# A change to a kernel

A Trainium2 kernel in raw Bass. Each change is traced through the code before it is run; then its result is given, and at the end why.

## The inputs

From the reference program:

~~~python
D_MODEL = 1024
BATCH = 1
SEQ = 512
DEPTH = 1
EPS = 1e-6
ROPE_THETA = 10000.0
NEG_INF = -1e30
SWA_HEADS = 8
SWA_KV_HEADS = 2
SWA_GROUP = SWA_HEADS // SWA_KV_HEADS
SWA_HEAD_DIM = 64
SWA_WINDOW = 128
SWA_BLOCK = 128
MLA_HEADS = 8
MLA_Q_RANK = 256
MLA_KV_RANK = 128
MLA_NOPE_DIM = 64
MLA_ROPE_DIM = 32
MLA_V_DIM = 64
MLA_QK_DIM = MLA_NOPE_DIM + MLA_ROPE_DIM
MLA_Q_BLOCK = 128
SWA_WIDTH = SWA_HEADS * SWA_HEAD_DIM
MLA_WIDTH = MLA_HEADS * MLA_V_DIM
MIX_WIDTH = SWA_WIDTH + MLA_WIDTH
IN_SIZES = (SWA_HEADS * SWA_HEAD_DIM,
            SWA_KV_HEADS * SWA_HEAD_DIM,
            SWA_KV_HEADS * SWA_HEAD_DIM,
            MLA_Q_RANK,
            MLA_KV_RANK,
            MLA_ROPE_DIM)
IN_WIDTH = int(sum(IN_SIZES))
IN_SPLITS = tuple(int(v) for v in np.cumsum(IN_SIZES)[:-1])
PEER_HEADS = 8
PEER_N_KEYS = 128
PEER_EXPERTS = PEER_N_KEYS * PEER_N_KEYS
PEER_QUERY_DIM = 256
PEER_HALF_DIM = PEER_QUERY_DIM // 2
PEER_TOPK = 16
PEER_TOKEN_BLOCK = 128
def setup_inputs(seed=0):
    out = dict(first_inputs(seed))
    for name, value in second_inputs(seed + 1).items():
        if name != "x":
            out[name + "_2"] = value
    return out
def setup_inputs(seed=0):
    import zlib
    import numpy as np
    out = dict(_drawn_inputs(seed))
    spreads = {}
    factors = {'b_ada': 2.761,
     'swa_sink': 8.0,
     'mla_q_norm': 8.0,
     'mla_kv_norm': 4.559,
     'out_norm_swa': 11.55,
     'out_norm_mla': 4.627,
     'final_norm': 2.718,
     'q_norm_g_2': 8.0,
     'k_norm_g_2': 8.0,
     'pool_b_2': 6.041,
     'pool_scale_2': 10.798,
     'norm2_g_2': 5.328}
    for name, (base, spread) in spreads.items():
        noise = np.random.default_rng([zlib.crc32(name.encode()), seed]).standard_normal(out[name].shape)
        drawn = base * np.exp(spread * noise) if base else spread * noise
        out[name] = __import__('jax').numpy.asarray(drawn.astype(out[name].dtype))
    for name, factor in factors.items():
        out[name] = (out[name] * factor).astype(out[name].dtype)
    return out
~~~

## The kernel

This version passes the check below. Parts that the changes do not touch are left out, as marked.

~~~python
from contextlib import ExitStack
import concourse.bass as bass
import numpy as np
from concourse import mybir
F32 = mybir.dt.float32
F32R = mybir.dt.float32r
U32 = mybir.dt.uint32
ALU = mybir.AluOpType
ACT = mybir.ActivationFunctionType
AX_X = mybir.AxisListType.X
P = 128
TOK = 512
# ... lines 13 to 20 left out
NH = 8
# ... lines 22 to 27 left out
TOPK = 16
NKEYS = 128
NPART = 16
# ... lines 31 to 34 left out
    pe.matmul(out, w_hi, x_hi, start=start, stop=False)
    pe.matmul(out, w_hi, x_lo, start=False, stop=False)
    return pe.matmul(out, w_lo, x_hi, start=False, stop=stop)
# ... lines 38 to 42 left out
        self.R, self.Q = raw_slots, split_slots
# ... lines 44 to 57 left out
        for n, (kind, _, _) in enumerate(items):
# ... lines 59 to 61 left out
    def loads(self, sp, first=0, last=None):
# ... lines 63 to 97 left out
        w_hi, w_lo = st.weights(s, k * P, k * P + P)
        mm = three_pass(pe, out, w_hi, w_lo, x_hi[:, k, :], x_lo[:, k, :], k == 0, k == nk - 1)
# ... lines 100 to 110 left out
class Norms:
    def __init__(self, ctx, nc, tag, bank, sq=None, rstd=None):
        self.sq = sq if sq is not None else ctx.enter_context(nc.sbuf_tensor(tag + "_sq", [P, 2, TOK], F32))
# ... lines 114 to 116 left out
        self.summed = nc.alloc_semaphore(tag + "_summed")
# ... lines 118 to 120 left out
    def squares(self, act, first, sources, ready=None):
# ... lines 122 to 155 left out
class Normed:
    def __init__(self, ctx, nc, tag, x=None, full=None):
        self.x = x if x is not None else ctx.enter_context(nc.sbuf_tensor(tag + "_x", [P, 2, TOK], F32))
        self.full = full if full is not None else ctx.enter_context(nc.sbuf_tensor(tag + "_full", [P, 2, TOK], F32))
# ... lines 160 to 187 left out
    def act(self, act, first, hi, blocks, shift=None):
# ... lines 189 to 195 left out
    def dve_scaled(self, dve, x, rstd, gain, shift, hi, lo):
        def rest(k):
            dve.wait_ge(self.hi_done, k + 1)
            full = self.full[:, k % 2, :]
            if shift is None:
                ins = dve.tensor_tensor(lo[:, k, :], full, hi[:, k, :].bitcast(F32), ALU.subtract)
            else:
                ins = dve.scalar_tensor_tensor(out=lo[:, k, :], in0=full, scalar=shift(k), in1=hi[:, k, :].bitcast(F32),
# ... lines 204 to 220 left out
        self.done = nc.alloc_semaphore(tag + "_done")
# ... lines 222 to 230 left out
    def dve(self, dve, n, out, C, S, ready, value, rows=slice(0, P)):
# ... lines 232 to 247 left out
        first, second = slice(0, HD), slice(HD, P)
# ... lines 249 to 252 left out
class Attention:
    LAG = 2
    def __init__(self, ctx, nc, tag, ps, units, ident, prob, probT, masked, outs, sinks):
        self.units, self.ident, self.outs, self.sinks = units, ident, outs, sinks
        self.prob, self.probT, self.masked = prob, probT, masked
        self.S = [ps[:, b, :] for b in (0, 1, 7)]
        self.PT = [ps[:, 2, :], ps[:, 3, :]]
        self.O = [ps[:, 4, :], ps[:, 5, :]]
        sb = lambda n, s: ctx.enter_context(nc.sbuf_tensor(f"{tag}_{n}", s, F32))
        sem = lambda n: nc.alloc_semaphore(f"{tag}_{n}")
# ... lines 263 to 265 left out
        self.bias_done, self.exp_done, self.turned = sem("bias_done"), sem("exp_done"), sem("turned")
# ... lines 267 to 388 left out
        self.banks, self.ident = banks, ident
        self.turned = nc.alloc_semaphore(tag + "_turned")
# ... lines 391 to 422 left out
def mixer1(nc, ps, xT, cols, mod, ident, ones, col, modc, xT_d, cols_d, sink_d, tabs_d, w_ada_d, w_in_d, w_q_up_d,
           w_kv_up_d, w_out_d):
    ADA_A = 2 * KD
    QLAT, KVLAT, KROPE, K, Q0, V, UPQ, UPK, UPV, OUT = 0, 2, 3, 4, 5, 9, 10, 18, 22, 26
# ... lines 427 to 435 left out
    with nc.cleanup_on_exit(), ExitStack() as ctx:
        sb = lambda n, s, d=F32: ctx.enter_context(nc.sbuf_tensor("a_" + n, s, d))
        sem = lambda n: nc.alloc_semaphore("a_" + n)
# ... lines 439 to 443 left out
        turn = Turn(ctx, nc, "a_turn", [ps[:, 2, :], ps[:, 3, :]], ident[:])
# ... lines 445 to 465 left out
        mod_step, kept, shared, ss_ready, ss_step = sem("mod_step"), sem("kept"), sem("shared"), sem("ss_ready"), sem("ss_step")
        root_done, scaled, added = sem("root_done"), sem("scaled"), sem("added")
# ... lines 468 to 482 left out
        with nc.Block() as block:
# ... lines 484 to 515 left out
            def _(pe):
                def ada(m):
# ... lines 518 to 524 left out
                    for k in range(KD):
                        mm = pe.matmul(ps[:, 6, m:m + 1], stream.raw[:, n % stream.R, k * P:k * P + P], cact[:, k:k + 1],
# ... lines 527 to 552 left out
                for j in range(2, 10):
                    if j == V:
                        out = bank(j)
                        pe.wait_ge(stream.lo_ready, j + 1)
                        for t in range(TT):
                            for k in range(KD):
                                w_hi, w_lo = stream.weights(j, k * P, k * P + P)
                                mm = three_pass(pe, out[:, t * P:t * P + P], in_hi[:, k, t * P:t * P + P],
# ... lines 561 to 573 left out
                for h in range(NH):
# ... lines 575 to 578 left out
                    for k in range(2):
                        a = (h % 4) * 2 * P + k * P
                        w_hi, w_lo = stream.weights(s, a, a + P)
                        mm = three_pass(pe, out, w_hi, w_lo, latn_hi[:, k, :], latn_lo[:, k, :], k == 0, k == 1)
# ... lines 583 to 586 left out
                for i in range(4):
                    j = UPK + i
                    w_hi, w_lo = stream.weights(12, i * P, i * P + P)
# ... lines 590 to 592 left out
                for t in range(TT):
                    j = UPV + t
                    w_hi, w_lo = stream.weights(12, TOK, 2 * TOK)
# ... lines 596 to 672 left out
            def _(dve):
# ... lines 674 to 723 left out
                for i in range(2 * TT):
                    o = o_tok[:, i // TT, i % TT, :]
                    dve.tensor_scalar(o, o, ss[:, i:i + 1], None, ALU.mult).then_inc(scaled, 1)
                stream.split_lo(dve, OUT_SLOT)
                stream.split_lo(dve, OUT_SLOT + 1)
                for n in range(KD):
                    turn.dve(dve, n, in_lo[:, n, :], in_hi[:, n, :], col("out_norm", n))
                for m in range(KD):
                    if m:
                        stream.split_lo(dve, OUT_SLOT + m - 1 + stream.Q)
                    dve.wait_ge(projected, OUT + m + 1)
                    dve.scalar_tensor_tensor(out=xT[:, m, :], in0=ps[:, m % 2, :], scalar=modc(2, m), in1=xT[:, m, :],
# ... lines 736 to 742 stand in the diff
        ps = ctx.enter_context(nc.psum_tensor("ps", [P, 8, TOK], F32))
        xT = ctx.enter_context(nc.sbuf_tensor("xT", [P, KD, TOK], F32))
        cols = ctx.enter_context(nc.sbuf_tensor("cols", [P, NCOLS], F32))
        mod = ctx.enter_context(nc.sbuf_tensor("mod", [P, 48], F32))
        ident = ctx.enter_context(nc.sbuf_tensor("ident", [P, P], F32))
        ones = ctx.enter_context(nc.sbuf_tensor("ones", [P, P], F32))
        def col(name, k=0):
            return cols[:, COLS[name] + k:COLS[name] + k + 1]
        def modc(part, k):
# ... lines 752 to 778 stand in the diff
        sb = lambda n, s, d=F32: ctx.enter_context(nc.sbuf_tensor("p_" + n, s, d))
        sem = lambda n: nc.alloc_semaphore("p_" + n)
        h_hi, h_lo = sb("h_hi", [P, KD, TOK], F32R), sb("h_lo", [P, KD, TOK], F32R)
        raw, hi, lo = sb("raw", [P, 4, SLOT]), sb("hi", [P, Q, SLOT], F32R), sb("lo", [P, Q, SLOT], F32R)
# ... lines 783 to 786 left out
        hot_j = hot[:, 2:4].rearrange("p a b (c n) -> p (a b) c n", c=BATCH)
        big = sb("big", [P, 4, 4 * TOK])
        keys = big[:, 0].rearrange("p (n k) -> p n k", n=NPART)
        cand = big[:, 1, 0:NH * NCAND].rearrange("p (h k) -> p h k", h=NH)
        cand_rest = big[:, 2, 0:NH * NCAND].rearrange("p (h k) -> p h k", h=NH)
        pick = big[:, 3].rearrange("p (s k) -> p s k", k=TOPK)
        even = big[:].rearrange("p a n -> p (a n)")
# ... lines 794 to 799 stand in the diff
        full = sb("full", [P, 2, TOK])
        top = full[:].rearrange("p b (t n a) -> p (b t) n a", n=NPART, a=TOPK)
        y_tok = sb("y_tok", [P, D])
        topi = y_tok[:].bitcast(U32).rearrange("p (t n a) -> p t n a", t=TT, n=NPART)
        topf = sb("topf", [P, TT, NPART, TOPK])
        best = sb("best", [P, TT, NH, TOPK])
        pos = sb("pos", [P, NH * TOPK], U32)
        part, partf = sb("part", [P, 4, NH * TOPK], U32), sb("partf", [P, 4, NH * TOPK])
        second = sb("second", [P, NH * TOPK])
# ... lines 809 to 821 stand in the diff
        hi_ready, lo_ready, projected, kept = sem("hi_ready"), sem("lo_ready"), sem("projected"), sem("kept")
        keys_in, scored, picked, step = sem("keys_in"), sem("scored"), sem("picked"), sem("step")
        iota_done, less_done, exp_done, tok_done, turned, laid = (sem("iota_done"), sem("less_done"), sem("exp_done"),
                                                                sem("tok_done"), sem("turned"), sem("laid"))
# ... lines 826 to 832 stand in the diff
        g_in, a_in = [sem("g_in0"), sem("g_in1")], [sem("a_in0"), sem("a_in1")]
        full_done, w_hi_done, w_done, mixed, summed_y = sem("full_done"), sem("w_hi_done"), sem("w_done"), sem("mixed"), sem("summed_y")
        fin_added, fin_done = sem("fin_added"), sem("fin_done")
        out_norms = Norms(ctx, nc, "p_out", ps[:, 2, :], hot[:, 0], hot[:, 1])
        PICKS = 5 * TT
        U0, V0 = NPART, BLOCKS
        ORDER = [2, 3, 4, 5, 6, 7, 0, 1]
        BEHIND = 5
        def batches(p):
            return range(p * B_LAP // (2 * PER_LAP), (p + 1) * B_LAP // (2 * PER_LAP))
        with nc.Block() as block:
            @block.sync
            def _(sp):
# ... lines 846 to 867 stand in the diff
                sp.dma_start(keys, keys_d).then_inc(keys_in, 16)
                for n in range(4, NPART):
                    sp.wait_ge(lo_ready, n - 3)
                    sp.dma_start(raw[:, n % 4, :], w_query_d[n]).then_inc(landed[n % 4], 16)
                for t in range(8):
# ... lines 873 to 935 stand in the diff
                    if s >= AHEAD:
                        pool.wait_ge(slot_done, s - AHEAD + 1)
                    pool.indirect_dma_start(rows[:, s % AHEAD, :], None, v_rows,
                                            bass.IndirectOffsetOnAxis(ap=v_row[:, s:s + 1], axis=0)).then_inc(row_in[s % AHEAD], 16)
                def fetch_cell(s):
                    pool.indirect_dma_start(slot_w[:, s:s + 1], None, a_cells,
# ... lines 942 to 955 stand in the diff
                    pool.wait_ge(a_stored[b], 32 * (TILES // 2))
                for s in range(2 * FETCH):
                    fetch_cell(s)
                for s in range(AHEAD, PICKED):
                    fetch_row(s)
                    if s - AHEAD + 2 * FETCH < PICKED:
                        fetch_cell(s - AHEAD + 2 * FETCH)
            @block.tensor
            def _(pe):
                def block_of(n, r, out, between=None):
                    pe.wait_ge(lo_ready, n + 1)
                    for k in range(KD):
                        s = slice(k * P, k * P + P)
                        mm = three_pass(pe, out, hi[:, r % 2, s], lo[:, r % 2, s], h_hi[:, k, :], h_lo[:, k, :], k == 0, k == KD - 1)
# ... lines 970 to 972 left out
                def scores(n):
# ... lines 974 to 976 left out
                    for t in range(TT):
                        mm = pe.matmul(ps[:, 2 + n % 2, t * NKEYS:(t + 1) * NKEYS], q[:, n % 2, t * P:t * P + P],
# ... lines 979 to 983 left out
                def gate(B, b):
                    pe.wait_ge(hot_done, B + 1)
                    pe.wait_ge(evicted, B + 1)
                    for c in range(BATCH):
                        mm = pe.matmul(ps[:, 2 + b % 4, c * NKEYS:(c + 1) * NKEYS], hot_i[:, b % HOT_FREE, c, :], hot_j[:, b % HOT_FREE, c, :],
                                       start=True, stop=True)
                    mm.then_inc(used, 1)
                def down(v, r, start=False, stop=False):
                    pe.wait_ge(lo_ready, v + (V0 + 1))
                    pe.wait_ge(w_done, v + 1)
                    for m in ORDER:
# ... lines 995 to 997 left out
                        mm = three_pass(pe, ps[:, m, 0:DTOK], hi[:, r % 2, s], lo[:, r % 2, s], w_hi[:, r % 2, :], w_lo[:, r % 2, :], start, stop)
# ... lines 999 to 1010 left out
                for n in range(2, NPART):
                    pe.wait_ge(kept, n - 1)
                    block_of(n, n, ps[:, n % 2, :])
                    scores(n - 1)
                scores(NPART - 1)
                with pe.Fori(0, (FIRST - 2) // 2) as i:
                    for r in range(2):
# ... lines 1018 to 1026 stand in the diff
                with pe.Fori(0, LAPS) as i:
                    for t in range(PER_LAP):
                        def gates(p):
                            for b in batches(p):
                                gate(B_LAP * i + b, b)
                        tile(PER_LAP * i + (U0 + FIRST + t), t, lambda: gates(2 * t))
                        gates(2 * t + 1)
# ... lines 1034 to 1040 stand in the diff
                    for t in range(4):
                        down(4 * i + t, t)
                for v in range(TILES - 4, TILES):
                    down(v, v, stop=v == TILES - 1)
# ... lines 1045 to 1047 left out
            def _(act):
                def split(n, r, landings):
                    act.wait_ge(landed[r], landings)
                    act.wait_ge(projected, n - 1)
                    act.activation(hi[:, r % 2, :], raw[:, r, :], ACT.Copy).then_inc(hi_ready, 1)
                def gelu(n, r, stored):
                    act.wait_ge(projected, n + 1)
                    if stored is not None:
                        act.wait_ge(a_stored[r % 2], stored)
                    act.activation(q[:, r % 2, :], ps[:, r % 2, :], ACT.Gelu).then_inc(kept, 1)
                def evict(B, b):
                    act.wait_ge(used, B + (HOT_FREE + 1))
# ... lines 1060 to 1065 stand in the diff
                    act.activation(hi[:, r % 2, :], raw[:, r, :], ACT.Copy).then_inc(hi_ready, 1)
                for n in range(Q):
                    act.wait_ge(landed[n], 16)
                    act.activation(hi[:, n, :], raw[:, n, :], ACT.Copy).then_inc(hi_ready, 1)
                norms.load_root(act, ones)
                norms.root(act, 0)
                normed.act(act, 0, h_hi, KD, lambda k: modc(3, k))
                for n in range(NPART):
# ... lines 1074 to 1076 left out
                    act.activation(q[:, n % 2, :], ps[:, n % 2, :], ACT.Copy).then_inc(kept, 1)
                    split(n + Q, (n + Q) % 4, 16 * ((n + Q) // 4 + 1))
                EXP_AT = FIRST - 4
                act.sem_inc(evicted, BANK_FREE)
                for t in range(2):
                    act.wait_ge(scored, NPART - 1 + t)
                    split(U0 + t + Q, t + Q, 16 * ((U0 + t + Q) // 4 + 1))
                    gelu(U0 + t, t, None)
                for t in range(2, FIRST):
                    split(U0 + t + Q, (t + Q) % 4, 16 * ((U0 + t + Q) // 4 + 1))
                    gelu(U0 + t, t, 32 * (t // 2))
                    if t == EXP_AT:
                        act.wait_ge(less_done, 1)
                        act.activation(best[:], best[:], ACT.Exp).then_inc(exp_done, 1)
# ... lines 1091 to 1097 stand in the diff
                            for b in batches(p):
                                if b % B_SUB == 0 and not first:
                                    act.wait_ge(g_stored[b // B_SUB], 16 * i)
                                evict(B_LAP * i + b, b)
                        n = PER_LAP * i + (U0 + FIRST + t)
                        gates(2 * t)
# ... lines 1104 to 1111 stand in the diff
                        split(4 * i + (U0 + r + Q), (r + Q) % 4, 16 * i + 16 * ((U0 + r + Q) // 4 + 1))
                        gelu(4 * i + (U0 + r), r, 64 * i + 32 * (r // 2))
                def weights_hi(v, r, first=False):
                    act.wait_ge(full_done, v + 1)
                    if not first:
                        act.wait_ge(mixed, v - 1)
                    act.activation(w_hi[:, r % 2, :], full[:, r % 2, 0:DTOK], ACT.Copy).then_inc(w_hi_done, 1)
                for v in range(2):
                    weights_hi(v, v, True)
# ... lines 1121 to 1137 stand in the diff
            def _(dve):
                steps = [0]
                def link(ins):
                    steps[0] += 1
                    ins.then_inc(step, 1)
                    dve.wait_ge(step, steps[0])
                def rest_of(n, r):
                    dve.wait_ge(hi_ready, n + 1)
                    dve.tensor_tensor(lo[:, r % 2, :], raw[:, r, :], hi[:, r % 2, :].bitcast(F32), ALU.subtract).then_inc(lo_ready, 1)
# ... lines 1147 to 1152 left out
                for n in range(NPART):
                    dve.wait_ge(scored, n + 1)
                    S = [ps[:, 2 + n % 2, t * NKEYS:(t + 1) * NKEYS] for t in range(TT)]
                    done = PICKS * n
                    for t in range(TT):
                        dve.max(top[:, t, n, 0:8], S[t]).then_inc(picked, 1)
                    dve.wait_ge(picked, done + TT)
# ... lines 1160 to 1162 left out
                    dve.wait_ge(picked, done + 3 * TT)
                    for t in range(TT):
                        dve.max(top[:, t, n, 8:16], rest[:, t, :]).then_inc(picked, 1)
                    dve.wait_ge(picked, done + 4 * TT)
# ... lines 1167 to 1173 stand in the diff
                    base, a0 = 0, 0
                    for na, nb in NARROW:
                        shape = [P, NH, na, nb]
                        last = dve.tensor_tensor(cand[:, :, base:base + na * nb].rearrange("p h (a b) -> p h a b", a=na),
                                                 halves[:, :, 0, a0:a0 + na].unsqueeze(3).broadcast_to(shape),
                                                 halves[:, :, 1, 0:nb].unsqueeze(2).broadcast_to(shape), ALU.add)
                        base, a0 = base + na * nb, a0 + na
# ... lines 1181 to 1205 left out
                    for s in range(2):
# ... lines 1207 to 1215 left out
                        else:
                            ins.then_inc(tok_done, 1)
                            dve.wait_ge(tok_done, s + 1)
                groups = best[:].rearrange("p t h k -> p (t h) k")
                shape = [P, TT * NH, TOPK]
                link(dve.tensor_copy(total[:], groups[:, :, 0]))
                dve.tensor_tensor(groups, groups, total[:].unsqueeze(2).broadcast_to(shape), ALU.subtract).then_inc(less_done, 1)
                dve.wait_ge(exp_done, 1)
                link(dve.reduce_sum(total[:], groups, AX_X))
# ... lines 1225 to 1230 stand in the diff
                link(dve.scalar_tensor_tensor(out=partf[:, 1, :], in0=j_of, scalar=float(NKEYS), in1=i_of, op0=ALU.mult, op1=ALU.add))
                link(dve.tensor_scalar(partf[:, 1, :], partf[:, 1, :], float(P), lane[:, 0:1], ALU.mult, ALU.add))
                dve.tensor_copy(a_cell[:], partf[:, 1, :]).then_inc(named, 1)
                shape4 = [P, BATCH, NKEYS]
                wanted = names[:].unsqueeze(1).broadcast_to(shape4)
                def hots(B, b):
                    def of(x):
                        return choice[x][:, bass.ds(B * BATCH, BATCH)].unsqueeze(2).broadcast_to(shape4)
                    dve.wait_ge(used, B + 1)
# ... lines 1240 to 1242 left out
                    dve.tensor_tensor(hot_j[:, b % HOT_FREE], hot_j[:, b % HOT_FREE], of(2), ALU.mult).then_inc(hot_done, 1)
                dve.wait_ge(lo_ready, U0 + FIRST)
                dve.wait_ge(laid, 3)
# ... lines 1246 to 1249 left out
                def lap(i, last=False):
                    for t in range(PER_LAP):
                        rest_of(PER_LAP * i + (U0 + FIRST + t + Q), (t + Q) % 4)
                        for p in (2 * t, 2 * t + 1):
# ... lines 1254 to 1289 stand in the diff
                        a = slice(s, s + FETCH)
                        dve.wait_ge(cell_in[k], 16 * FETCH)
                        dve.tensor_tensor(slot_w[:, a], slot_w[:, a], g_of[:, a], ALU.mult).then_inc(slot_ready, 1)
                        dve.wait_ge(slot_ready, k + 1)
# ... lines 1294 to 1296 left out
                    else:
                        dve.wait_ge(slot_done, s)
                        ins = dve.scalar_tensor_tensor(out=y_tok[:], in0=rows[:, s % AHEAD, :], scalar=slot_w[:, s:s + 1], in1=y_tok[:],
                                                       op0=ALU.mult, op1=ALU.add)
                    ins.then_inc(slot_done, 1)
                weigh(0)
# ... lines 1303 to 1309 stand in the diff
                            slot(s)
                for c, m in enumerate(ORDER):
                    dve.wait_ge(summed_y, c + 1)
                    dve.scalar_tensor_tensor(out=xT[:, m, :], in0=ps[:, m, :], scalar=modc(5, m), in1=xT[:, m, :],
                                             op0=ALU.mult, op1=ALU.add).then_inc(fin_added, 1)
                out_norms.inverse(dve, 0, KD, D)
                dve.wait_ge(out_norms.rstd_ready, 1)
                for m in range(KD):
                    dve.scalar_tensor_tensor(out=xT[:, m, :], in0=xT[:, m, :], scalar=col("final_norm", m),
                                             in1=out_norms.rstd[:, 0, :], op0=ALU.mult, op1=ALU.mult).then_inc(fin_done, 1)
def mixer2(nc, ps, xT, ident, ones, col, tabs_d, w_in2_d, pool_w_d, w_out2_d):
    K, Q0, V, U0, POOL, OUT = 0, 1, 5, 6, 10, 14
# ... lines 1322 to 1325 left out
    PAD = max(POOL_WINDOWS) // 2
    LONG = TOK + 2 * PAD
    with nc.cleanup_on_exit(), ExitStack() as ctx:
        sb = lambda n, s, d=F32: ctx.enter_context(nc.sbuf_tensor("b_" + n, s, d))
        sem = lambda n: nc.alloc_semaphore("b_" + n)
# ... lines 1331 to 1335 left out
        turn = Turn(ctx, nc, "b_turn", [ps[:, 2, :], ps[:, 3, :]], ident[:])
# ... lines 1337 to 1346 left out
        loaded, kept, head_normed, padded, pool_step = sem("loaded"), sem("kept"), sem("head_normed"), sem("padded"), sem("pool_step")
        pool_done, pool_hi_done, pool_lo_done = sem("pool_done"), sem("pool_hi_done"), sem("pool_lo_done")
        mix_full, mix_hi, mix_lo, added = sem("mix_full"), sem("mix_hi"), sem("mix_lo"), sem("added")
# ... lines 1350 to 1361 left out
        with nc.Block() as block:
# ... lines 1363 to 1370 left out
            def _(pe):
# ... lines 1372 to 1381 left out
                for j in range(2, 10):
                    pe.wait_ge(kept, j - 1)
                    if j == V:
                        pe.wait_ge(stream.lo_ready, j + 1)
                        for t in range(TT):
                            for k in range(KD):
                                w_hi, w_lo = stream.weights(j, k * P, k * P + P)
                                mm = three_pass(pe, ps[:, j % 2, t * P:t * P + P], in_hi[:, k, t * P:t * P + P],
# ... lines 1390 to 1399 left out
                for g in range(4):
# ... lines 1401 to 1406 left out
                    w_hi, w_lo = stream.weights(10, g * P, g * P + P)
# ... lines 1408 to 1421 left out
            def _(pool):
                pool.memset(u[:], 0.0).then_inc(padded, 1)
                steps = 0
                for g, w in enumerate(POOL_WINDOWS):
# ... lines 1426 to 1434 left out
                    first = PAD - w // 2
# ... lines 1436 to 1532 left out
def swiglu(nc, ps, xT, ones, col, w_gu_d, w_down_d, out_d):
# ... lines 1534 to 1537 left out
    with nc.cleanup_on_exit(), ExitStack() as ctx:
        sb = lambda n, s, d=F32: ctx.enter_context(nc.sbuf_tensor("f_" + n, s, d))
        sem = lambda n: nc.alloc_semaphore("f_" + n)
# ... lines 1541 to 1545 left out
        silu, full = norms.sq, normed.full
        landed = [sem(f"landed{i}") for i in range(RAW)]
        hi_ready, lo_ready, projected = sem("hi_ready"), sem("lo_ready"), sem("projected")
        silu_done, full_done, act_hi_done, act_lo_done = sem("silu_done"), sem("full_done"), sem("act_hi_done"), sem("act_lo_done")
        summed, added, stored = sem("summed"), sem("added"), sem("stored")
# ... lines 1551 to 1685 left out
    C, S = rotation_tables(HD, pos, None)
    put("C_swa", np.tile(C, (2, 1)))
    put("S_swa", np.tile(S, (2, 1)))
    C, S = rotation_tables(ROPE_D, pos, None)
# ... lines 1690 to 1701 left out
def blocks_of(w):
    K, M = w.shape
# ... lines 1704 to 1736 left out
        "xT": x, "cols": cols, "sink": np.tile(a["swa_sink"][0][None, :], (P, 1)), "tabs": shape_tables(),
# ... lines 1738 to 1759 left out
~~~

## The check

Each version is built for the chip and then run in the instruction-level simulator with its race detector on. The run must end, and the outputs must be finite and agree with the reference within bounds. A version can fail by a data race, a semaphore race, a deadlock, NaN or inf, wrong values, a read of memory that it has not written, or a refusal by the build. The simulator fills memory that was never written with NaN and refuses most reads of bytes that still belong to an earlier tile. The race detector takes semaphore waits and drains, with what follows from them, as order. Queue order serves between TensorE's matmuls and transposes, except in the row-tile case below; on another engine it does not order a compute instruction's write after an earlier compute instruction's read, whatever the distance. It also counts as data races, when nothing orders them, two engines on one PSUM bank and 32-partition quadrant, reads included; two matmuls from different row tiles of one tiling mode into one bank and quadrant; and two Pool instructions in which different Q7 cores both read or both write the same 16 partitions, the cores being counted from each operand's start partition. A wait on an engine's compute instruction covers its earlier compute instructions. Most reads of SBUF or PSUM bytes last written under another tensor's name are refused, padding included.

## Change 1, to the kernel above

~~~diff
--- before.py
+++ after.py
@@ -736,7 +736,8 @@
                                              op0=ALU.mult, op1=ALU.add).then_inc(added, 1)
 def program(nc, xT_d, cols_d, sink_d, tabs_d, w_ada_d, w_in_d, w_q_up_d, w_kv_up_d, w_out_d, w_query_d, keys_d,
             U_d, V_d, w_in2_d, pool_w_d, w_out2_d, w_gu_d, w_down_d, out_d):
-    G_d = nc.dram_tensor("gates", (P, 3 * P // 32, NKEYS * 32), F32, kind="Internal").ap()
+    G_d = nc.dram_tensor("gates", (P, NKEYS, 2 * P), F32, kind="Internal").ap()
+    G_turned_d = nc.dram_tensor("turned_gates", (P, P // 32, NKEYS * 32), F32, kind="Internal").ap()
     A_d = nc.dram_tensor("activations", (P, NKEYS, 3 * P), F32, kind="Internal").ap()
     S_d = nc.dram_tensor("slot_activations", (NKEYS, P, P), F32, kind="Internal").ap()
     with ExitStack() as ctx:
@@ -752,27 +753,29 @@
             return mod[:, part * KD + k:part * KD + k + 1]
         mixer1(nc, ps, xT, cols, mod, ident, ones, col, modc, xT_d, cols_d, sink_d, tabs_d, w_ada_d, w_in_d, w_q_up_d,
                w_kv_up_d, w_out_d)
-        peer(nc, ps, xT, ident, ones, col, modc, w_query_d, keys_d, U_d, V_d, G_d, A_d, S_d)
+        peer(nc, ps, xT, ident, ones, col, modc, w_query_d, keys_d, U_d, V_d, G_d, G_turned_d, A_d, S_d)
         mixer2(nc, ps, xT, ident, ones, col, tabs_d, w_in2_d, pool_w_d, w_out2_d)
         swiglu(nc, ps, xT, ones, col, w_gu_d, w_down_d, out_d)
-def peer(nc, ps, xT, ident, ones, col, modc, w_query_d, keys_d, U_d, V_d, G_d, A_d, S_d):
+def peer(nc, ps, xT, ident, ones, col, modc, w_query_d, keys_d, U_d, V_d, G_d, G_turned_d, A_d, S_d):
     TILES, Q = NKEYS, 2
-    FIRST, MIDDLE, WEIGHED = 28, 48, 80
+    FIRST, MIDDLE = 28, 16
     DT = TT - 1
     DTOK = DT * P
+    ST = DT - 1
+    STOK = ST * P
     PICKED = NH * TOPK
     BATCH, SUB = 4, 32
-    LAPS, PER_LAP = 6, MIDDLE // 6
-    B_LAP = DTOK // BATCH // LAPS
+    LAPS, PER_LAP = 2, MIDDLE // 2
+    B_LAP = P // BATCH // LAPS
     B_SUB = SUB // BATCH
-    SUBS = DTOK // SUB
+    SUBS = P // SUB
     GT = 8
     GROUPS = TILES // GT
     BLOCKS = NPART + TILES
     AHEAD = 8
     SLOT_TILE = [8 + s * 118 // PICKED for s in range(PICKED)]
     FETCH = 16
-    assert FIRST + MIDDLE < WEIGHED and PER_LAP % 4 == 0 and B_LAP == 2 * B_SUB
+    assert PER_LAP % 4 == 0 and B_LAP == 2 * B_SUB and TILES // GT == NPART
     NARROW = (4, TOPK), (TOPK - 4, 4)
     NCAND = 4 * TOPK + (TOPK - 4) * 4
     with nc.cleanup_on_exit(), ExitStack() as ctx:
@@ -794,6 +797,7 @@
         odd_G = h_hi[:].bitcast(F32).rearrange("p k n -> p (k n)")
         odd_A = h_lo[:].bitcast(F32).rearrange("p k n -> p (k n)")
         G = [even[:, 0:GT * DTOK], odd_G[:, 0:GT * DTOK]]
+        G_scattered, G_turned = [g[:, 0:GT * STOK] for g in G], [g[:, GT * STOK:] for g in G]
         act_in = [even[:, GT * DTOK:2 * GT * DTOK], odd_A[:, 0:GT * DTOK]]
         q = sb("q", [P, 2, TOK])
         rest = sb("rest", [P, TT, NKEYS])
@@ -809,13 +813,14 @@
         total = sb("total", [P, TT * NH])
         tok = sb("tok", [P, 3, TT, NH * TOPK])
         iota, names = sb("iota", [P, TOPK]), sb("names", [P, NKEYS])
-        choice = [sb(n, [P, DTOK]) for n in ("choice_i", "choice_j", "choice_g")]
+        choice = [sb(n, [P, P]) for n in ("choice_i", "choice_j", "choice_g")]
         dense = sb("dense", [P, 2, NKEYS, SUB])
         flat = dense[:].rearrange("p b j c -> p (b j c)")
         rows = flat.rearrange("p (r d) -> p r d", d=D)
-        G_up = [flat[:, b * GT * DTOK:(b + 1) * GT * DTOK] for b in range(2)]
+        zeros = flat[:, 0:GT * STOK]
         w_hi, w_lo = sb("w_hi", [P, 2, DTOK], F32R), sb("w_lo", [P, 2, DTOK], F32R)
-        lane = sb("lane", [P, 1])
+        lane = sb("lane", [P, ST])
+        g_cell = sb("g_cell", [P, ST, PICKED], U32)
         v_row, a_cell = sb("v_row", [P, PICKED], U32), sb("a_cell", [P, PICKED], U32)
         slot_w = sb("slot_w", [P, PICKED])
         landed = [sem(f"landed{r}") for r in range(4)]
@@ -826,7 +831,7 @@
         a_stored, g_stored = [sem("a_stored0"), sem("a_stored1")], [sem("g_stored0"), sem("g_stored1")]
         eq_done, hot_done, used, evicted = sem("eq_done"), sem("hot_done"), sem("used"), sem("evicted")
         HOT_FREE, BANK_FREE = 4, 4
-        gates_up, weighed = [sem("gates_up0"), sem("gates_up1")], sem("weighed")
+        zero_made, zeroed, added = sem("zero_made"), sem("zeroed"), [sem(f"added{t}") for t in range(ST)]
         named, row_in = sem("named"), [sem(f"row_in{r}") for r in range(AHEAD)]
         cell_in = [sem(f"cell_in{g}") for g in range(PICKED // FETCH)]
         slot_ready, slot_done = sem("slot_ready"), sem("slot_done")
@@ -846,22 +851,19 @@
                 def u_load(n, tile, r):
                     sp.wait_ge(lo_ready, n - 3)
                     sp.dma_start(raw[:, r, :], U_d[bass.ds(tile, 1)].rearrange("o p n -> p (o n)")).then_inc(landed[r], 16)
-                def spill(tile, e, upto=None):
-                    if upto is None:
-                        sp.wait_ge(kept, tile + (U0 + 1))
-                    else:
-                        sp.wait_ge(weighed, upto)
+                def spill(tile, e):
+                    sp.wait_ge(kept, tile + (U0 + 1))
                     sp.dma_start(A_d[:, bass.ds(tile, 1), :].rearrange("p o n -> p (o n)"), q[:, e, 0:DTOK]).then_inc(a_stored[e], 16)
                     sp.dma_start(S_d[bass.ds(tile, 1)].rearrange("o p n -> p (o n)"), q[:, e, DTOK:TOK]).then_inc(a_stored[e], 16)
                 def v_load(tile, r):
                     sp.wait_ge(lo_ready, tile + (V0 - 3))
                     sp.dma_start(raw[:, r, :], V_d[:, bass.ds(tile, 1), :].rearrange("p o n -> p (o n)")).then_inc(landed[r], 16)
-                def group(g, gp, first=False, gates=True):
+                def group(g, gp, first=False):
                     if not first:
                         sp.wait_ge(w_done, GT * g - GT)
-                    if gates:
-                        sp.dma_start(G[gp].rearrange("p (s n) -> p s n", s=SUBS),
-                                     G_d[:, :, bass.ds(g * (GT * SUB), GT * SUB)]).then_inc(g_in[gp], 16)
+                    sp.dma_start(G_scattered[gp].rearrange("p (n c) -> p n c", n=GT), G_d[:, bass.ds(GT * g, GT), :]).then_inc(g_in[gp], 16)
+                    sp.dma_start(G_turned[gp].rearrange("p (s n) -> p s n", s=SUBS),
+                                 G_turned_d[:, :, bass.ds(g * (GT * SUB), GT * SUB)]).then_inc(g_in[gp], 16)
                     sp.dma_start(act_in[gp].rearrange("p (n c) -> p n c", n=GT), A_d[:, bass.ds(GT * g, GT), :]).then_inc(a_in[gp], 16)
                 for n in range(4):
                     sp.dma_start(raw[:, n, :], w_query_d[n]).then_inc(landed[n], 16)
@@ -873,63 +875,64 @@
                     u_load(t + U0, t, t % 4)
                     if t >= BEHIND:
                         spill(t - BEHIND, (t - BEHIND) % 2)
-                turn = (WEIGHED + BEHIND) // 4
-                with sp.Fori(2, turn) as i:
+                with sp.Fori(2, TILES // 4 - 2) as i:
                     for r in range(4):
                         u_load(4 * i + (r + U0), 4 * i + r, r)
                         spill(4 * i + (r - BEHIND), (r - BEHIND) % 2)
-                for r in range(4):
-                    u_load(4 * turn + r + U0, 4 * turn + r, r)
-                    t = 4 * turn + r - BEHIND
-                    spill(t, t % 2, t - WEIGHED + 1 if t >= WEIGHED else None)
-                with sp.Fori(turn + 1, TILES // 4 - 2) as i:
-                    for r in range(4):
-                        u_load(4 * i + (r + U0), 4 * i + r, r)
-                        spill(4 * i + (r - BEHIND), (r - BEHIND) % 2, 4 * i + (r - BEHIND - WEIGHED + 1))
-                for b in range(2):
-                    sp.wait_ge(g_stored[b], 16 * (SUBS // 2))
-                group(0, 0, True)
                 for t in range(TILES - 8, TILES):
                     u_load(t + U0, t, t % 4)
-                    spill(t - BEHIND, (t - BEHIND) % 2, t - BEHIND - WEIGHED + 1)
+                    spill(t - BEHIND, (t - BEHIND) % 2)
+                    if t == TILES - 5:
+                        for b in range(2):
+                            sp.wait_ge(g_stored[b], 16 * (SUBS // 2))
+                        for x in range(ST):
+                            sp.wait_ge(added[x], 16 * PICKED)
+                        group(0, 0, True)
                 for t in range(TILES - BEHIND, TILES):
                     if t < TILES - BEHIND + 4:
                         v_load(t - TILES + BEHIND, t - TILES + BEHIND)
-                    spill(t, t % 2, t - WEIGHED + 1)
+                    spill(t, t % 2)
                 sp.wait_ge(projected, BLOCKS)
                 group(1, 1, True)
                 for t in range(4, 2 * GT):
                     v_load(t, t % 4)
-                def pair(i, gates):
+                for b in range(2):
+                    sp.wait_ge(a_stored[b], 32 * (TILES // 2))
+                with sp.Fori(1, GROUPS // 2) as i:
                     for gp in range(2):
-                        group(2 * i + gp, gp, gates=gates)
+                        group(2 * i + gp, gp)
                         for t in range(GT):
                             v_load(2 * GT * i + (GT * gp + t), t % 4)
-                with sp.Fori(1, WEIGHED // (2 * GT)) as i:
-                    pair(i, True)
-                with sp.Fori(WEIGHED // (2 * GT), GROUPS // 2) as i:
-                    pair(i, False)
             @block.gpsimd
             def _(pool):
                 def rest_of(n, r):
                     pool.wait_ge(hi_ready, n + 1)
                     pool.tensor_tensor(lo[:, r % 2, :], raw[:, r, :], hi[:, r % 2, :].bitcast(F32), ALU.subtract).then_inc(lo_ready, 1)
-                def store(s, b):
-                    pool.wait_ge(evicted, B_SUB * s + (BANK_FREE + B_SUB))
-                    pool.dma_start(G_d[:, bass.ds(s, 1), :].rearrange("p o n -> p (o n)"),
-                                   dense[:, b].rearrange("p j c -> p (j c)")).then_inc(g_stored[b], 16)
-                pool.iota(lane[:], [[1, 1]], base=0, channel_multiplier=1, allow_small_or_imprecise_dtypes=True).then_inc(iota_done, 1)
+                pool.memset(zeros, 0.0).then_inc(zero_made, 1)
+                for t in range(ST):
+                    pool.iota(lane[:, t:t + 1], [[1, 1]], base=t * P, channel_multiplier=1, allow_small_or_imprecise_dtypes=True).then_inc(iota_done, 1)
                 pool.iota(iota[:], [[1, TOPK]], base=0, channel_multiplier=0, allow_small_or_imprecise_dtypes=True).then_inc(iota_done, 1)
                 pool.iota(names[:], [[1, NKEYS]], base=0, channel_multiplier=0, allow_small_or_imprecise_dtypes=True).then_inc(iota_done, 1)
+                pool.wait_ge(zero_made, 1)
                 pool.wait_ge(lo_ready, Q)
-                for n in range(Q, NPART):
-                    rest_of(n, n % 4)
+                for n in range(NPART):
+                    if n >= Q:
+                        rest_of(n, n % 4)
+                    pool.dma_start(G_d[:, n * GT:(n + 1) * GT, :].rearrange("p n c -> p (n c)"), zeros).then_inc(zeroed, 16)
                 with pool.Fori(0, FIRST // 4) as i:
                     for r in range(4):
                         rest_of(4 * i + (U0 + r), r)
-                with pool.Fori(0, LAPS) as i:
-                    for b in range(2):
-                        store(2 * i + b, b)
+                g_cells = G_d.rearrange("p n (c o) -> (p n c) o", o=1)
+                pool.wait_ge(zeroed, 16 * NPART)
+                pool.wait_ge(tok_done, 3)
+                pool.wait_ge(named, 1)
+                for h in range(NH):
+                    for t in range(ST):
+                        if h:
+                            pool.wait_ge(added[t], 16 * TOPK * h)
+                        for s in range(h * TOPK, (h + 1) * TOPK):
+                            pool.indirect_dma_start(g_cells, bass.IndirectOffsetOnAxis(ap=g_cell[:, t, s:s + 1], axis=0),
+                                                    tok[:, 2, t, s:s + 1], None, compute_op=ALU.add).then_inc(added[t], 16)
                 v_rows = V_d.rearrange("i j d -> (i j) d")
                 a_cells = S_d.rearrange("n p (c o) -> (n p c) o", o=1)
                 def fetch_row(s):
@@ -942,14 +945,7 @@
                                             bass.IndirectOffsetOnAxis(ap=a_cell[:, s:s + 1], axis=0)).then_inc(cell_in[s // FETCH], 16)
                 for b in range(2):
                     pool.wait_ge(g_stored[b], 16 * (SUBS // 2))
-                for g in range(WEIGHED // GT, GROUPS):
-                    done = GT * g - GT - WEIGHED
-                    if done > 0:
-                        pool.wait_ge(weighed, done)
-                    pool.dma_start(G_up[g % 2].rearrange("p (s n) -> p s n", s=SUBS),
-                                   G_d[:, :, g * GT * SUB:(g + 1) * GT * SUB]).then_inc(gates_up[g % 2], 16)
-                pool.wait_ge(named, 2)
-                pool.wait_ge(weighed, TILES - WEIGHED)
+                pool.wait_ge(named, 3)
                 for s in range(AHEAD):
                     fetch_row(s)
                 for b in range(2):
@@ -1018,9 +1014,7 @@
                         tile(2 * i + (U0 + r), r)
                 pe.wait_ge(tok_done, 3)
                 for x in range(3):
-                    for t in range(DT):
-                        mm = pe.transpose(ps[:, 4 + x, t * P:t * P + P], tok[:, x, t, :], ident[:])
-                    mm.then_inc(turned, 1)
+                    pe.transpose(ps[:, 4 + x, 0:P], tok[:, x, ST, :], ident[:]).then_inc(turned, 1)
                 for t in range(FIRST - 2, FIRST):
                     tile(U0 + t, t)
                 pe.wait_ge(laid, 3)
@@ -1034,7 +1028,7 @@
                 with pe.Fori((FIRST + MIDDLE) // 4, TILES // 4) as i:
                     for r in range(4):
                         tile(4 * i + (U0 + r), r)
-                pe.wait_ge(evicted, DTOK // BATCH + BANK_FREE)
+                pe.wait_ge(evicted, P // BATCH + BANK_FREE)
                 for v in range(4):
                     down(v, v, start=v == 0)
                 with pe.Fori(1, TILES // 4 - 1) as i:
@@ -1060,6 +1054,9 @@
                     at = (b % B_SUB) * BATCH
                     act.activation(dense[:, b // B_SUB, :, at:at + BATCH], ps[:, 2 + b % 4, :].rearrange("p (c j) -> p j c", c=BATCH),
                                    ACT.Copy).then_inc(evicted, 1)
+                    if (b + 1) % B_SUB == 0:
+                        act.wait_ge(evicted, B + (BANK_FREE + 1))
+                        act.dma_start(G_turned_d[:, B // B_SUB, :], dense[:, b // B_SUB].rearrange("p j c -> p (j c)")).then_inc(g_stored[b // B_SUB], 16)
                 def V(v, r, landings):
                     act.wait_ge(landed[r], landings)
                     act.wait_ge(mixed, v - 1)
@@ -1091,7 +1088,7 @@
                     if t == FIRST - 2:
                         for x in range(3):
                             act.wait_ge(turned, x + 1)
-                            act.activation(choice[x][:], ps[:, 4 + x, 0:DTOK], ACT.Copy).then_inc(laid, 1)
+                            act.activation(choice[x][:], ps[:, 4 + x, 0:P], ACT.Copy).then_inc(laid, 1)
                 def lap(i, first=False):
                     for t in range(PER_LAP):
                         def gates(p):
@@ -1104,8 +1101,9 @@
                         split(n + Q, (t + Q) % 4, (PER_LAP // 4 * 16) * i + 16 * ((U0 + FIRST + t + Q) // 4 + 1))
                         gelu(n, t, (PER_LAP // 2 * 32) * i + 32 * ((FIRST + t) // 2))
                         gates(2 * t + 1)
+                act.wait_ge(zeroed, 16 * NPART)
                 lap(0, True)
-                with act.Fori(1, LAPS) as i:
+                for i in range(1, LAPS):
                     lap(i)
                 with act.Fori((FIRST + MIDDLE) // 4, TILES // 4) as i:
                     for r in range(4):
@@ -1121,17 +1119,10 @@
                 for v in range(2, 4):
                     V(v, v, 16 * (V0 // 4 + 1))
                     weights_hi(v, v)
-                with act.Fori(1, WEIGHED // 4) as i:
+                with act.Fori(1, TILES // 4) as i:
                     for r in range(4):
                         V(4 * i + r, r, 16 * i + 16 * (V0 // 4 + 1))
                         weights_hi(4 * i + r, r)
-                with act.Fori(WEIGHED // (2 * GT), GROUPS // 2) as i:
-                    for gp in range(2):
-                        act.wait_ge(a_in[gp], 16 * i + 16)
-                        for t in range(GT):
-                            v = 2 * GT * i + (GT * gp + t)
-                            V(v, t % 4, 64 * i + 16 * ((V0 + GT * gp + t) // 4 + 1))
-                            act.activation(w_hi[:, t % 2, :], act_in[gp][:, t * DTOK:(t + 1) * DTOK], ACT.Copy).then_inc(w_hi_done, 1)
                 out_norms.squares(act, 0, [xT[:, m, :] for m in ORDER], fin_added)
                 out_norms.root(act, 0)
             @block.vector
@@ -1167,7 +1158,7 @@
                     for t in range(TT):
                         dve.max_index(topi[:, t, n, 8:16], top[:, t, n, 8:16], rest[:, t, :]).then_inc(picked, 1)
                     dve.wait_ge(picked, done + 5 * TT)
-                dve.wait_ge(iota_done, 3)
+                dve.wait_ge(iota_done, ST + 2)
                 link(dve.tensor_copy(topf[:], topi))
                 for t in range(TT):
                     halves = top[:, t, :, :].rearrange("p (h s) a -> p h s a", s=2)
@@ -1225,6 +1216,12 @@
                 link(dve.reciprocal(total[:], total[:]))
                 dve.tensor_tensor(tok[:, 2, :, :].rearrange("p t (h k) -> p (t h) k", h=NH), groups,
                                   total[:].unsqueeze(2).broadcast_to(shape), ALU.mult).then_inc(tok_done, 1)
+                for t in range(ST):
+                    link(dve.scalar_tensor_tensor(out=partf[:, t, :], in0=tok[:, 0, t, :], scalar=float(NKEYS), in1=tok[:, 1, t, :],
+                                                  op0=ALU.mult, op1=ALU.add))
+                    link(dve.tensor_scalar(partf[:, t, :], partf[:, t, :], float(STOK), lane[:, t:t + 1], ALU.mult, ALU.add))
+                dve.tensor_copy(g_cell[:], partf[:, 0:ST, :]).then_inc(named, 1)
+                dve.wait_ge(named, 1)
                 i_of, j_of, g_of = tok[:, 0, DT, :], tok[:, 1, DT, :], tok[:, 2, DT, :]
                 link(dve.scalar_tensor_tensor(out=partf[:, 0, :], in0=i_of, scalar=float(NKEYS), in1=j_of, op0=ALU.mult, op1=ALU.add))
                 dve.tensor_copy(v_row[:], partf[:, 0, :]).then_inc(named, 1)
@@ -1254,36 +1251,28 @@
                             for b in batches(p):
                                 if not last or b + HOT_FREE < B_LAP:
                                     hots(B_LAP * i + (b + HOT_FREE), b)
-                with dve.Fori(0, LAPS - 1) as i:
-                    lap(i)
-                lap(LAPS - 1, True)
-                def weigh_up(t):
-                    g, c = divmod(t, GT)
-                    if c == 0:
-                        dve.wait_ge(gates_up[g % 2], 16 * ((g - WEIGHED // GT) // 2 + 1))
-                    dve.wait_ge(kept, U0 + t + 1)
-                    a = q[:, t % 2, 0:DTOK].rearrange("p (s c) -> p s c", c=SUB)
-                    dve.tensor_tensor(a, a, G_up[g % 2].rearrange("p (s j c) -> p s j c", j=GT, c=SUB)[:, :, c, :], ALU.mult).then_inc(weighed, 1)
-                for t in range(FIRST + MIDDLE, TILES):
-                    if t + Q < TILES:
-                        rest_of(U0 + t + Q, (t + Q) % 4)
-                    if t >= WEIGHED:
-                        weigh_up(t)
+                lap(0)
+                lap(1, True)
+                with dve.Fori((FIRST + MIDDLE) // 4, TILES // 4 - 1) as i:
+                    for r in range(4):
+                        rest_of(4 * i + (U0 + r + Q), (r + Q) % 4)
+                for t in range(TILES - 4 + Q, TILES):
+                    rest_of(U0 + t, t % 4)
                 def weigh(v):
                     g, t = divmod(v, GT)
                     if t == 0:
-                        dve.wait_ge(g_in[g % 2], 16 * (g // 2 + 1))
+                        dve.wait_ge(g_in[g % 2], 32 * (g // 2 + 1))
                         dve.wait_ge(a_in[g % 2], 16 * (g // 2 + 1))
                     if v >= 2:
                         dve.wait_ge(w_done, v - 1)
-                    dve.tensor_tensor(full[:, v % 2, 0:DTOK].rearrange("p (s c) -> p s c", c=SUB),
-                                      act_in[g % 2][:, t * DTOK:(t + 1) * DTOK].rearrange("p (s c) -> p s c", c=SUB),
-                                      G[g % 2].rearrange("p (s j c) -> p s j c", j=GT, c=SUB)[:, :, t, :], ALU.mult).then_inc(full_done, 1)
+                    a = act_in[g % 2][:, t * DTOK:(t + 1) * DTOK]
+                    dve.tensor_tensor(full[:, v % 2, 0:STOK], a[:, 0:STOK], G_scattered[g % 2][:, t * STOK:(t + 1) * STOK], ALU.mult)
+                    dve.tensor_tensor(full[:, v % 2, STOK:DTOK].rearrange("p (s c) -> p s c", c=SUB),
+                                      a[:, STOK:].rearrange("p (s c) -> p s c", c=SUB),
+                                      G_turned[g % 2].rearrange("p (s j c) -> p s j c", j=GT, c=SUB)[:, :, t, :], ALU.mult).then_inc(full_done, 1)
                 def weights_lo(v):
-                    g, t = divmod(v, GT)
-                    w = full[:, v % 2, 0:DTOK] if v < WEIGHED else act_in[g % 2][:, t * DTOK:(t + 1) * DTOK]
                     dve.wait_ge(w_hi_done, v + 1)
-                    dve.tensor_tensor(w_lo[:, v % 2, :], w, w_hi[:, v % 2, :].bitcast(F32), ALU.subtract).then_inc(w_done, 1)
+                    dve.tensor_tensor(w_lo[:, v % 2, :], full[:, v % 2, 0:DTOK], w_hi[:, v % 2, :].bitcast(F32), ALU.subtract).then_inc(w_done, 1)
                 def slot(s):
                     if s % FETCH == 0:
                         k = s // FETCH
@@ -1303,7 +1292,7 @@
                 for v in range(TILES):
                     rest_of(V0 + v, v % 4)
                     weights_lo(v)
-                    if v + 1 < WEIGHED:
+                    if v + 1 < TILES:
                         weigh(v + 1)
                     for s in range(PICKED):
                         if SLOT_TILE[s] == v:
~~~

### Trace

**Step 1. Hunks in order.**
- Program: G_d becomes (128,128,256). G_turned_d (128,4,4096) is new and is passed to peer.
- Constants: ST=2, STOK=256, MIDDLE=16, LAPS=2, PER_LAP=8, B_LAP=16, B_SUB=8, SUBS=4. WEIGHED goes.
- Views and buffers: G_scattered and G_turned inside G; zeros inside dense; choice shrinks to [P,128]; lane is [P,2]; g_cell is new.
- Semaphores: zero_made, zeroed and added[2] in; gates_up and weighed out.
- SP: spill waits only on kept. group issues two gate DMAs (32 on g_in). Group 0 moves to t=123. An a_stored wait precedes the last loop.
- Pool: memset, 16 zero DMAs, 256 scatter-adds. store and the G_up loads go.
- PE: one transpose per x; the evicted wait shrinks.
- ACT: stores G_turned_d, waits zeroed, and its weighed-tail loop goes.
- DVE: computes g_cell; weigh_up goes; weigh is in two parts.

**Step 2. Space and views.** choice loses 3×256×4 = 3072 B per partition. g_cell adds 1024 and lane adds 4, so the total falls. G[gp] has 3072 floats: scattered 0:2048, turned 2048:3072, which is 4×8×32. zeros is 8×256 = 2048 of dense's 8192. All fit.

**Step 3. Zeroing.** Are the zero bytes ready and kept? `pool.memset(zeros, 0.0)` increments zero_made, and the Pool waits for it before the first DMA. Sixteen DMAs of 8 rows cover all 128. dense is next written by ACT's evict, behind `act.wait_ge(zeroed, 16 * NPART)` = 256, the sum of all increments. The scatter waits on the same 256.

**Step 4. Cell index.** g_cell = (i·128 + j)·256 + lane, with `base=t * P` making lane[:, t] = 128t + p. The maximum is 4,194,303, below 2^24, so fp32 holds it exactly. g_cells flattens (p n c), so p=i and n=j. a_cell uses n=j, p=i in S_d, and v_row is i·128+j, so tile=j and partition=i agree. a_cell still uses lane[:, 0:1] = p. iota_done gets 2+1+1 = 4 = ST+2.

**Step 5. partf reuse on DVE.** Each `scalar_tensor_tensor` and in-place `tensor_scalar` is linked through step. g_cell's copy reads partf[:,0:2]; the next writer of partf[:,0] follows `dve.wait_ge(named, 1)`. tok[:,0] and tok[:,1] were finished by the tok_done waits. named goes 1 (g_cell), 2 (v_row), 3 (a_cell); the Pool waits 1 before scattering and 3 before fetching.

**Step 6. Scatter-adds.** Can two adds meet in one cell? The Trainium skill's page on DMA says that indices must be unique in one accumulating DMA, and that accumulates to the same bytes need the earlier one's semaphore. In one DMA the 128 partitions are 128 different tokens, hence different cells. Between t=0 and t=1 the tokens differ again. Within one head the 16 picks come from NARROW rows 0–3 × 16 and rows 4–15 × 4, which are disjoint, so the pairs differ. Different heads may repeat a pair: `pool.wait_ge(added[t], 16 * TOPK * h)` needs 256h, exactly everything issued on that semaphore. For h=1 that is 256, for h=7 1792. The final total is 2048 = 16·PICKED. The data tok[:,2] waits on tok_done 3. Accumulation from the Pool queue is legal. The remaining dependence is that the detector judges these by the cells touched.

**Step 7. Turned gates.** Laps are 0 and 1. At b=7, B=7, evicted is 4+8 = 12 and the wait asks B+5 = 12. Stores occur at B=7,15,23,31 to s=0..3. Lap 1 rewrites dense[0] at b=0 behind g_stored[0] ≥ 16, and dense[1] at b=8 likewise. The end value 32 equals 16·(SUBS//2). B is a Python integer now, so `B // B_SUB` is a plain index. PE's wait 32+4 = 36 matches 32 evictions plus the initial 4. The transposed block is tok[:, x, 2, :], tokens 256–383. The last hots call is B=31, columns 124–127, inside choice.

**Step 8. rest_of coverage.** The Pool does n up to 43 and DVE waits lo_ready 44. Lap DVE calls do n=46..61. `Fori(11, 31)` starts at 62 and ends at 141; the tail does 142 and 143 at slots 2 and 3. The printed lines do not show n=44 and 45; those lie in unchanged omitted lines. ACT's U loop now starts at tile 44 = 28+16.

**Step 9. SP.** `Fori(2, 30)` loads tiles 8..119 and spills 3..114; the tail spills 115..122, then 123..127. At t=123 SP waits g_stored 32 and added 2048. Does that block itself? The scatter needs DVE, ACT's Exp at tile 24, the Pool's own `rest_of` calls up to n=43 and earlier DMAs, and the stores need tiles up to 45 and gates, all loaded. No cycle forms. A_d tiles 0..7 are complete by then: the kept wait of a later tile implies ACT's a_stored wait for the tile two before. big's earlier contents are finished since the hots, behind g_stored, follow all top-k work. Group 1 writes h_hi after projected 144.

**Step 10. Removed weighed waits.** weighed guarded the in-place q product and G_up. Both are gone, so kept alone orders the spill of q, and gelu still waits on a_stored. The Pool's rows share dense with the last turned store; `pool.wait_ge(g_stored[b], 32)` stays. The new SP wait of a_stored 2048 orders the remaining A_d reads; it follows v_load(15), which needs lo_ready 156, reachable with groups 0 and 1.

**Step 11. weigh.** g_in gets 32 per group, and the wait is 32·(g//2+1), so a partial landing of one DMA cannot satisfy it. The next refill of that half waits w_done GT·(g−1), after its last reader. The first tensor_tensor has no increment, but full_done on the second covers it by the stated rule. Token order s·32 + c in G_turned matches at = (b%8)·4 + c. full[v%2] is rewritten after w_done v−1, which implies the ACT read and the w_lo read. weights_lo now reads full for every v, and ACT produces w_hi for v=4..127 in `Fori(1, 32)`.

**Step 12. Weighing.** No fault was met. The riskiest access is the set of concurrent scatter-adds into G_d, closed by distinct tokens and picks plus the per-head added wait. A detector that counted the whole destination of an indirect DMA would report a data race there. The forecast is that the version passes.

Verdict before the run: it passes the check (chance of passing: 77 in 100).

### Result

The version passed the check. It also gave the right result on a Trainium2 chip.

## Why change 1 passed

A near version failed with a data race:

~~~text
RaceCondition: Single-core race (core 0)
WRITE(p_dense) without proper synchronization with prior op READ(p_dense) that updates p_zeroed to 256, but this WRITE only waited on p_zeroed >= 0 since its last clear or decrement (1 increments before that are not counted). The prior op is SDMA packets on SWDGE queue 0 (qPoolDynamic) engines 0,1,2,3,4,5,6,7,8,9,10,11,12,13,14,15 (#15 on engine 0).
Prior Instruction I-4446 :  PL DMACopy out=[dt.float32@gates_set+30720:[[32768, 128], [1, 2048]]] in=[dt.float32@p_dense_set:[[8192, 128], [1, 2048]]] queue=qPoolDynamic mode=Copy oob_is_err=True cce_op=AluOpType.bypass single_packet=False ant_dge_precooked=False  update:S[p_zeroed]+=16
[cut]
~~~

From that version to this one:

~~~diff
--- before.py
+++ after.py
@@ -1102,4 +1102,5 @@
                         gelu(n, t, (PER_LAP // 2 * 32) * i + 32 * ((FIRST + t) // 2))
                         gates(2 * t + 1)
+                act.wait_ge(zeroed, 16 * NPART)
                 lap(0, True)
                 for i in range(1, LAPS):
~~~

`zeros = flat[:, 0:GT * STOK]` is 2048 floats of `dense`, and sixteen Pool-queue DMAs read it into G_d. ACT's `evict` later writes `dense` through `act.activation(dense[:, b // B_SUB, :, at:at + BATCH], ...)`. `evict` waits on `used`, and `lap(0, True)` skips the g_stored wait, so neither covers the zero DMAs. lo_ready does not either: Pool instructions after a `dma_start` show that it was issued, not that its read has ended. What orders the pair is `act.wait_ge(zeroed, 16 * NPART)`, value 256, all sixteen increments.

The near version lacks only that line. Its message names the read: I-4446, `gates_set+30720`. 30720 is 15 × 2048, so this is the last zero DMA, whose increment brings p_zeroed to 256. The write waited only on `p_zeroed >= 0`. The message does not name the writer, likely ACT's first evict, as the added line stands just before it.

The rule comes from the message and the check: a compute instruction's write after a DMA's read needs a wait or an explicit drain that covers it. The Trainium skill's DMA page agrees that only the full completion count shows all data landed. The near version on a chip: not run.

The trace in hindsight. The forecast was right. Step 3 decided it: it tied `zeros` inside dense to ACT's evict and closed the pair with the zeroed wait at 256, the order that the near version lacked. Recounted: cell maximum 4,194,303, evicted 12 and 36, rest_of numbers 46 to 61, 62 to 141, then 142 and 143, added total 2048. Step 8 left numbers 44 and 45 to omitted lines. Step 6's distinct picks within a head rest partly on the omitted selection lines. The pass settles for the checker the doubt about a race between scatter-adds, and the chip run also gave right values; that run alone does not prove every order.

To carry over. When a DMA source is an alias of a buffer that another engine fills later, find the wait on the DMA's full completion count, that engine's own or one that its waits lead back to, before its first write; for a Pool DMA, as here, a wait on Pool's later compute instructions shows only issue, unless Pool had itself waited for the DMA or drained it.
